# A change to a kernel

A Trainium2 kernel in raw Bass. Each change is traced through the code before it is run; then its result is given, and at the end why.

## The inputs

From the reference program:

~~~python
D_MODEL = 1024
BATCH = 1
SEQ = 512
DEPTH = 2
F_WIDTH = D_MODEL
F_GROUP_DIM = 128
F_GROUPS = F_WIDTH // F_GROUP_DIM
RET_HEADS = 4
RET_DK = D_MODEL // RET_HEADS
RET_DV = D_MODEL // RET_HEADS
RET_QK = RET_HEADS * RET_DK
RET_V = RET_HEADS * RET_DV
CHUNK = 128
ROPE_BASE = 10000.0
DECAY_OFFSET_FWD = 0.0
DECAY_OFFSET_BWD = 0.5
D_FF = 2816
CONV_WIDTH = 3
N_MOD = 6
EPS = 1e-6
IN_SIZES = (F_WIDTH, RET_QK, RET_QK, RET_V, RET_V, D_MODEL, D_MODEL)
D_IN = F_WIDTH + 2 * RET_QK + 2 * RET_V + 2 * D_MODEL
DEPTH_2 = 1
CTX_LEN = 256
GRID_W = 64
N_MOD_2 = 9
M_HEADS = 4
M_HD = 128
M_W = M_HEADS * M_HD
CONV_W = 3
POOL_WINDOWS = (2, 4, 8, 16)
POOL_GROUPS = len(POOL_WINDOWS)
POOL_W = 512
POOL_GW = POOL_W // POOL_GROUPS
MIX_W = M_W + POOL_W
M_COLS = 3 * M_W + 4 * M_HEADS
IN_COLS = M_COLS + POOL_W
_drawn_inputs = setup_inputs
def setup_inputs(seed=0):
    out = dict(first_inputs(seed))
    for name, value in second_inputs(seed + 1).items():
        if name != "x":
            out[name + "_2"] = value
    return out
def setup_inputs(seed=0):
    import zlib
    import numpy as np
    out = dict(_drawn_inputs(seed))
    spreads = {}
    factors = {'norm1_g': 6.387,
     'norm2_g': 5.009,
     'conv_b': 5.343,
     'conv_b_2': 3.691,
     'i_bias_2': 8.0,
     'head_norm_2': 4.978}
    for name, (base, spread) in spreads.items():
        noise = np.random.default_rng([zlib.crc32(name.encode()), seed]).standard_normal(out[name].shape)
        drawn = base * np.exp(spread * noise) if base else spread * noise
        out[name] = __import__('jax').numpy.asarray(drawn.astype(out[name].dtype))
    for name, factor in factors.items():
        out[name] = (out[name] * factor).astype(out[name].dtype)
    return out
~~~

## The kernel

This version passes the check below. Parts that the changes do not touch are left out, as marked.

~~~python
from contextlib import ExitStack
import numpy as np
import concourse.bass as bass
from concourse import mybir
F32 = mybir.dt.float32
F32R = mybir.dt.float32r
ALU = mybir.AluOpType
ACT = mybir.ActivationFunctionType
S = 512
C = 256
D = 1024
DT = 8
FF = 2816
NH = 4
EPS = 1e-6
GATE_ROWS = 36
# ... lines 17 to 19 left out
NSLOT = 18
# ... lines 21 to 28 left out
MODS = [("ada", 0, v, t) for t in range(8) for v in (1, 0)] + \
# ... lines 30 to 39 left out
    def __init__(self, name, sem, plan, step=1):
        self.name, self.sem, self.step, self.n = name, sem, step, 0
        self.dry = plan.dry
        self.value = {} if plan.dry else plan.values[name]
        plan.values[name] = self.value
    def up(self, *names):
        self.n += self.step
        for name in names:
            self.value[name] = self.n
        return self.step
# ... lines 50 to 55 left out
    def wait_ge(self, signal, *name):
        value = signal.at(name)
        if self.passed.get(signal.name, 0) < value:
            self.passed[signal.name] = value
            self.e.wait_ge(signal.sem, value)
# ... lines 61 to 63 left out
        self.freed = [None] * size
        self.place = {} if plan.dry else plan.places[name]
        plan.places[name] = self.place
    def wait(self, lane, i):
        if self.freed[i] is not None:
            signal, was = self.freed[i]
            lane.wait_ge(signal, *was)
    def hand(self, i, signal, *freed):
        self.freed[i] = (signal, freed)
    def take(self, lane, name, signal, *freed):
        i = self.n % self.size
        self.n += 1
        self.wait(lane, i)
        before = self.freed[i]
        self.freed[i] = (signal, freed)
        self.place[name] = i, before and (before[0].name, before[1])
        return i
    def put(self, lane, i, name, signal, *freed):
        self.wait(lane, i)
        self.freed[i] = (signal, freed)
        self.place[name] = i, None
        return i
    def of(self, *name):
        return self.place[name][0] if name in self.place else 0
    def before(self, *name):
        return self.place[name][1] if name in self.place else None
# ... lines 90 to 98 left out
        which, l, v, t = MODS[m]
# ... lines 100 to 115 left out
        for _ in range(2 if self.d == 0 else 1):
# ... lines 117 to 128 left out
        some, of = self.pace
# ... lines 130 to 137 left out
def program(nc, ws, wm, xT, cT, params, cond, consts, max_rows, out, plan):
    dry, chunks, upto = plan.dry, plan.chunks, plan.upto
    signals = {}
    ctx = ExitStack()
    with ctx:
        def signal(name, step=1):
            signals[name] = Signal(name, ctx.enter_context(nc.semaphore(f"s_{name}")), plan, step)
# ... lines 145 to 147 left out
        mm = signal("mm")
        whi, hi, ev, sq = (signal(n) for n in ("whi", "hi", "ev", "sq"))
        wlo, lo, dv, ssq, modv = (signal(n) for n in ("wlo", "lo", "dv", "ssq", "modv"))
        plo, pssq, power, padd, pw = (signal(n) for n in ("plo", "pssq", "pow", "padd", "pw"))
# ... lines 152 to 156 left out
        par_in, cond_in, idn_in, dft_in, c_in, rope_in, sel_in, mask_in, stored = (
# ... lines 158 to 161 left out
        HH = sb("HH", [128, DT, S], F32R)
        HL = sb("HL", [128, DT, S], F32R)
        GH = sb("GH", [128, NSLOT, S], F32R)
        GL = sb("GL", [128, NSLOT, S], F32R)
# ... lines 166 to 169 left out
        SCR = sb("SCR", [128, 7, S])
        SSQ = sb("SSQ", [128, S])
        PAR = sb("PAR", [128, NP])
        MOD = sb("MOD", [128, 2, 48])
# ... lines 174 to 178 left out
        IDN = sb("IDN", [128, 128])
# ... lines 180 to 183 left out
        TAB = sb("TAB", [128, 2048])
        MASK = TAB[:, 0:896]
        ROPE = [TAB[:, 896:1408], TAB[:, 1408:1920]]
        TRI = [TAB[:, 1024:1152], TAB[:, 1152:1280]]
# ... lines 188 to 194 left out
        GC = sb("GC", [128, 10, GATE_ROWS])
        DV = sb("DV", [128, 8])
# ... lines 197 to 203 left out
        PS = [ctx.enter_context(nc.psum_tensor(f"ps{i}", [128, S], F32)) for i in range(8)]
        STAT, DEN = PS[6], PS[7]
# ... lines 206 to 219 stand in the diff
            return PS[banks.of(*name)]
        def par(name, i, n=1):
# ... lines 222 to 244 left out
        def spans(c, d):
            j = c - 2
            return (0, S) if c < 2 else ((128 * j, S) if d == 0 else (0, 128 * (j + 1)))
# ... lines 248 to 251 left out
        def maximum(h, d):
            return Z[:, 4 + 2 * (h % 2) + d, :]
        def max_landed(h, d):
            return max_in[2 * (h % 2) + d], "mx", h, d
# ... lines 256 to 280 left out
        def folded_weights(i):
            name, l, _, q = chunks[i][0]
# ... lines 283 to 287 left out
        def reciprocal(g):
            return (SCR[:, 5, :], SCR[:, 6, :], SSQ[:, :], TAB[:, 1280:1792])[g]
# ... lines 290 to 296 stand in the diff
        n += 1
        for h in range(NH):
# ... lines 299 to 308 left out
        WEIGHED = {}
        n = 0
        for h in range(NH):
            for c in range(6):
                for d in range(2):
# ... lines 314 to 319 stand in the diff
            def block(*specs):
                if cur["used"] + len(specs) > 8:
# ... lines 322 to 335 left out
            def mm3(o, wh, wl, mh, ml, start, stop, **more):
                e.matmul(o, wh, mh, start=start, stop=False, **more)
                e.matmul(o, wh, ml, start=False, stop=False, **more)
                return e.matmul(o, wl, mh, start=False, stop=stop, **more)
# ... lines 340 to 404 left out
            def stat_free():
                if stat["free"]:
                    s, name = stat["free"]
                    pe.wait_ge(s, *name)
# ... lines 409 to 432 left out
            def spread(col, t):
                return e.matmul(STAT[:, t * 128:t * 128 + 128], col.to_broadcast([128, 128]), IDN[:, :], start=True, stop=True)
            def rms_last(k, n, freed_by, *freed):
                pe.wait_ge(power, k)
                pe.wait_ge(idn_in, "idn")
                for t in range(n // 128):
                    inst = spread(V4[:, 4 + t:5 + t], t)
                done(inst, ("bc", k))
                stat["free"] = (freed_by, freed)
# ... lines 442 to 566 left out
                def sums(h):
                    rms_first(("r", l, h), S, 1, 1)
# ... lines 569 to 608 left out
                def up(c):
                    p = take_bank(("up", l, c), dv, "up", l, c)
                    lin(("up", l, c), 8, lambda k: ("ffn_up", l, k * 128, c * 128), hx, p[:, :])
# ... lines 612 to 776 left out
            pe.wait_ge(lo, "h", ("an", 1, 1), 7)
# ... lines 778 to 803 left out
            def columns_of_gates():
# ... lines 805 to 807 left out
                for c in range(10):
                    src = T3[:, c * 128:c * 128 + 128] if c < 6 else T1[:, (c - 4) * 128:(c - 3) * 128]
# ... lines 810 to 812 left out
            def sums_bank(h, d):
                if h == 1:
# ... lines 815 to 821 stand in the diff
                for c in range(4):
                    inst = mm3(pu[c][:, :], HH[:, k, c * 128:c * 128 + 128], HL[:, k, c * 128:c * 128 + 128], wh, wl, k == 0, k == 7)
# ... lines 824 to 829 left out
            output_gate(3)
            qk_w = {}
# ... lines 832 to 838 stand in the diff
                    pe.wait_ge(dv, *SCORE_OF[n - 2], 1)
                return PS[4 + n % 2]
            def q_and_k(h, which, P):
                a0 = h * 768
                if h == 0:
                    qk_w["wk"] = held(min(which, 1))
                elif which < 2:
                    qk_w["wk"] = block(("w_q" if which == 0 else "w_k", h, 0, 0))
                n, cols = (S, slice(a0 + 256, a0 + 768)) if which < 2 else (C, slice(a0, a0 + 256))
                inst = mm3(P[:, 0:n], *qk_w["wk"], UH[:, cols], UL[:, cols], True, True)
                if h:
                    ended(inst, ("qk", h, which))
                else:
                    done(inst, ("qk", h, which), *([("w", cur["n"])] if which == 0 else []))
            def scores(h, c):
                P = score_bank("sc", h, c)
# ... lines 855 to 862 stand in the diff
                        pe.wait_ge(modv, "m", len(MODS) - 1)
                    else:
# ... lines 865 to 877 stand in the diff
                    done(inst, ("sum", h, c, d))
            def denominators(h):
# ... lines 880 to 885 left out
            def head_sums(h):
                pe.wait_ge(sq, "hn", h)
                stat_free()
                for t in range(4):
                    inst = e.matmul(STAT[:, t:t + 1], SSQ[:, t * 128:t * 128 + 128], OC[:, 2:3], start=True, stop=True)
# ... lines 891 to 901 stand in the diff
                p = PS[banks.put(pe, g % 2, ("pm", g), dv, "pm", g)]
                for t in range(4):
                    ph, _ = block(*[("poolm", g, t * 128, q * 128) for q in range(4)])
# ... lines 905 to 910 left out
            def pool_out(g):
                p = PS[banks.put(pe, 2 + g % 2, ("po", g), lo, "po", g)]
                pe.wait_ge(lo, "pm", g)
                done(mm3(p[:, :], *held(2 + g), *hx(g % 2), True, True), ("po", g))
# ... lines 915 to 918 left out
            pool_mean(1)
            close()
# ... lines 921 to 934 stand in the diff
                    if k == 0:
                        if nn < 2:
                            pe.wait_ge(dv, "nrm", NH - 2, nn)
                        elif nn < 4:
                            pe.wait_ge(dv, *SCORE_OF[max(SCORE_OF) - (1 if (max(SCORE_OF) % 2) != nn % 2 else 0)], 1)
                        else:
                            pe.wait_ge(dv, "nrm", NH - 1, nn - 4)
                    pe.wait_ge(lo, *(("po", k - 4) if k > 3 else ("mix", k)))
# ... lines 943 to 945 left out
                        ended(inst, ("wo", nn))
                    elif cur["used"] == 8:
# ... lines 948 to 984 stand in the diff
            early((2, 0), (2, 1), (2, 2))
            normalize(NH - 1, 1)
# ... lines 987 to 992 left out
            for nn in range(5, 8):
                if nn < 6:
                    pe.wait_ge(dv, "nrm", NH - 1, nn - 4)
# ... lines 996 to 1006 left out
        def scalar(e):
            act = Lane(e)
            at = {"w": 0}
            def weights(name=None, ahead=AHEAD):
                want = -1 if name is None else upto.get(name, -1)
                while at["w"] <= min(want + ahead, len(chunks) - 1):
                    i = at["w"]
                    src, wh, _ = low_stage(i)
# ... lines 1015 to 1019 left out
                    of = folded_weights(i)
                    if of:
                        act.wait_ge(pw, "wsum", *of)
                        e.activation(wh[:, 0:512], SD("wsum", *of), ACT.Copy)
                        e.activation(wh[:, 512:1024], src[:, 512:1024], ACT.Copy).then_inc(whi.sem, whi.up(("w", i)))
# ... lines 1025 to 1036 left out
            def mod_work(m, d):
                which, l, v, d = MODS[m]
# ... lines 1039 to 1044 left out
            def high(dst, src, *name, **more):
                e.activation(dst, src, ACT.Identity if "bias" in more else ACT.Copy, **more).then_inc(hi.sem, hi.up(name))
            def take(name, freed_by, *freed):
                return SCR[:, sa.take(act, name, freed_by, *freed), :]
# ... lines 1049 to 1052 left out
                    e.activation(SSQ[:, 0:n], src, ACT.Square).then_inc(sq.sem, sq.up(("sq", k, t)))
                else:
                    T = take(("sq", k, t), *((mm, "ss", k) if k in IN_TURN and t == (1 if k[0] == "r" else 7) else added_by(k, t)))
                    e.activation(T[:, 0:n], src, ACT.Square).then_inc(sq.sem, sq.up(("sq", k, t)))
# ... lines 1057 to 1386 left out
            def last_gate():
                act.wait_ge(mm, "og", 3)
                e.activation(Z[:, 3, :], bank("og", 3)[:, :], ACT.Exp, scale=-1.0).then_inc(ev.sem, ev.up(("og", 3)))
# ... lines 1390 to 1408 left out
            e.activation(T2, T2, ACT.Ln, bias=1.0).then_inc(ev.sem, ev.up(("a3",)))
            for h in range(NH):
                weights(("uc", h))
                parts = (("ux", S, h * 768 + 256), ("uc", C, h * 768))
                for part, (name, n, a) in enumerate(parts):
                    T = take((name, h), lo, "u", h, part)[:, 0:n]
                    act.wait_ge(mm, "uc", h)
                    e.activation(T, bank(name, h)[:, 0:n], ACT.Identity, scale=par("cw2", 4 + h),
                                 bias=par("cb2", h)).then_inc(ev.sem, ev.up((name, h)))
# ... lines 1418 to 1429 left out
            def running_max(h, d):
                if h < 2:
                    act.wait_ge(max_out, "rows")
                    act.wait_ge(padd, "out+", ("ao", 0, 0), 6)
                else:
                    act.wait_ge(ev, "e", h - 2, 5, d)
                    act.wait_ge(dv, "g1", h - 2, 5, d)
                s = max_in[2 * (h % 2) + d]
                e.dma_start(maximum(h, d), max_rows[4 * d + h:4 * d + h + 1, :].to_broadcast([128, S])).then_inc(
                    s.sem, s.up(("mx", h, d)))
# ... lines 1440 to 1443 left out
            act.wait_ge(dv, "gct")
            act.wait_ge(mm, "tr")
            e.activation(GC[:, 6:10, :].rearrange("p a b -> p (a b)"), STAT[:, 216:360], ACT.Exp,
                         scale=-1.0).then_inc(ev.sem, ev.up(("fc",)))
            for h in range(2):
# ... lines 1449 to 1456 stand in the diff
                if which < 2:
                    n, dst = S, GH[:, 12 + which, :]
                else:
                    n, dst = C, UH[:, h * 768:h * 768 + 256]
                if which:
                    high(dst, P[:, 0:n], "qk", h, which, scale=128.0 ** -0.5)
                else:
# ... lines 1464 to 1498 stand in the diff
                    act.wait_ge(mm, "dt", h - 1)
# ... lines 1500 to 1513 stand in the diff
            def pool_mean(g):
                act.wait_ge(dv, "pm", g)
                act.wait_ge(mm, *(("po", g - 2) if g >= 2 else ("og", 3)))
                high(HH[:, g % 2, :], reciprocal(g), "pm", g)
            def pool_out(g):
# ... lines 1519 to 1525 stand in the diff
                high(GH[:, 14 + c, :], bank("pu", c)[:, :], "pu", c)
            last_gate()
            weights(("pm", 1), ahead=1)
            pool_mean(0)
# ... lines 1530 to 1568 stand in the diff
            for nn in range(8):
                weights(("wo", nn))
# ... lines 1571 to 1574 left out
                e.activation(Z[:, nn, :], PS[WOB[nn]][:, :], ACT.Copy).then_inc(ev.sem, ev.up(("wo", nn)))
# ... lines 1576 to 1584 left out
        def vector(e):
            dve = Lane(e)
            at = {"w": 0}
            def weights(name=None, ahead=AHEAD):
                want = -1 if name is None else upto.get(name, -1)
                while at["w"] <= min(want + ahead, len(chunks) - 1):
                    i = at["w"]
                    src, wh, wl = low_stage(i)
                    of = folded_weights(i)
                    if chunks[i][0][0] == "poolm":
                        if split_done(i)[0] is wlo:
                            dve.wait_ge(landed[i % NS], "w", i)
                            dve.wait_ge(mm, "w", i - NW)
                            e.tensor_copy(wh, src).then_inc(wlo.sem, wlo.up(("w", i)))
                    elif of:
# ... lines 1600 to 1602 left out
                        e.tensor_tensor(wl[:, 512:1024], src[:, 512:1024], wh[:, 512:1024].bitcast(F32), ALU.subtract).then_inc(
# ... lines 1604 to 1613 left out
            def mod_work(m, d):
                which, l, v, t = MODS[m]
# ... lines 1616 to 1618 left out
                if which == "ada":
                    dve.wait_ge(ev, "silu")
                    bias, res = par("adab", l * 48 + v * 8 + t), MOD[:, l, v * 8 + t:v * 8 + t + 1]
                else:
                    dve.wait_ge(ev, "cond", d)
                    bias, res = par("bmod", v * 16 + 2 * t + d), MOD2[:, v * 8 + t, d:d + 1]
# ... lines 1625 to 1639 left out
            def made(inst, *name):
                inst.then_inc(dv.sem, dv.up(name))
            def take(name, freed_by, *freed):
                return SCR[:, 4 + sd.take(dve, name, freed_by, *freed), :]
            def low(dst, src, high_part, *name):
                dve.wait_ge(hi, *name)
                e.tensor_tensor(dst, src, high_part.bitcast(F32), ALU.subtract).then_inc(lo.sem, lo.up(name))
# ... lines 1647 to 1655 left out
                e.tensor_tensor(SSQ[:, 0:n], SSQ[:, 0:n], SA("sq", k, t)[:, 0:n], ALU.add).then_inc(
                    ssq.sem, ssq.up(("sum", k, t)))
# ... lines 1658 to 1660 left out
                e.tensor_tensor(A[:, 0:n], A[:, 0:n], SA("sq", k, t + 1)[:, 0:n], ALU.add).then_inc(
                    ssq.sem, ssq.up(("pair", k, t)))
            def rms_first(k, n):
                nt = n // 128
                dve.wait_ge(mm, "ss", k)
                if NORMS.index(k):
                    dve.wait_ge(power, NORMS[NORMS.index(k) - 1])
                sums = DEN if k in TILE_SUMS else STAT
                made(e.tensor_scalar(V4[:, 0:nt], sums[:, 0:nt], EPS, None, ALU.add), "eps", k)
# ... lines 1670 to 1693 left out
            def token_mix(l):
# ... lines 1695 to 1787 left out
                for n in range(8):
# ... lines 1789 to 1791 left out
                    A, B = bank("ya", l, n), SA("yb", l, n)
# ... lines 1793 to 1800 left out
                def part_a(h):
                    for w in range(2):
# ... lines 1803 to 1807 left out
                        B = take(("ropeB", l, h, w, 0), dv, "rot", l, h, w, 0)
                        As = [take(("ropeA", l, h, w, half), lo, "qk", l, h, w, half) for half in range(2)]
                        for half, A in enumerate(As):
                            if half:
                                B = take(("ropeB", l, h, w, 1), dv, "rot", l, h, w, 1)
# ... lines 1813 to 1898 left out
            def conv_ffn(l):
# ... lines 1900 to 1911 left out
                for half in range(2):
                    for jj in range(11):
# ... lines 1914 to 1928 left out
                        A, B = SA("up", l, j0), SA("up", l, 22 + j0)
# ... lines 1930 to 1941 left out
                        made(e.scalar_tensor_tensor(out=X[:, n, :], in0=bank("dn", l, half, n)[:, :],
                                                    scalar=MOD[:, l, 40 + n:41 + n], in1=X[:, n, :], op0=ALU.mult,
                                                    op1=ALU.add), "x", "dn", l, half, n)
# ... lines 1945 to 2168 left out
            weights(("tr",))
            dve.wait_ge(mm, "tr")
            made(e.tensor_copy(GC[:, 0:6, :].rearrange("p a b -> p (a b)"), STAT[:, 0:216]), "gct")
# ... lines 2172 to 2184 stand in the diff
                    n, dst = C, (UH[:, h * 768:h * 768 + 256], UL[:, h * 768:h * 768 + 256])
                if which:
                    low_of(dst[1], P[:, 0:n], dst[0], 128.0 ** -0.5, ALU.mult, "qk", h, which)
                else:
# ... lines 2189 to 2214 stand in the diff
                if h:
                    dve.wait_ge(mm, "nb", h - 1, 1)
                for d in range(2):
                    made(e.tensor_tensor(DV[:, 4 * d:4 * d + 4], STAT[:, d:8:2], GC[:, 6:10, 32 * d + h], ALU.max), "dmax", h)
                dve.wait_ge(dv, "dmax", h)
# ... lines 2220 to 2232 stand in the diff
                made(e.tensor_scalar(G, G, 1.0, 1e38, ALU.add, ALU.min), "og+1", i)
                dve.wait_ge(dv, "og+1", i)
                made(e.reciprocal(G, G), "og", 3)
            def head_norm(h):
                A = SN("dn", h, 0)
                dve.wait_ge(mm, "bc", ("hn", h))
                dve.wait_ge(sq, "hn", h)
                made(e.scalar_tensor_tensor(out=A, in0=A, scalar=par("hn", h), in1=STAT[:, :], op0=ALU.mult, op1=ALU.mult), "hn1", h)
# ... lines 2241 to 2247 stand in the diff
                dve.wait_ge(sel_in, "sel")
                made(e.tensor_tensor(T, bank("pm", g)[:, :], T, ALU.mult), "pm", g)
            def pool_low(g):
                low(HL[:, g % 2, :], reciprocal(g), HH[:, g % 2, :], "pm", g)
            def pool_out(g):
                low_of(HL[:, 4 + g, :], bank("po", g)[:, :], HH[:, 4 + g, :], par("ps", g), ALU.mult, "po", g)
# ... lines 2254 to 2256 left out
            weights(("pm", 1), ahead=1)
            pool_low(0)
# ... lines 2259 to 2305 stand in the diff
                weights(("wo", nn))
                if nn > 4:
# ... lines 2308 to 2316 left out
        def gpsimd(e):
# ... lines 2318 to 2325 left out
            def add_square(k, t):
                pool.wait_ge(sq, "sq", k, t)
# ... lines 2328 to 2330 left out
                e.tensor_tensor(SSQ[:, :], SSQ[:, :], SA("sq", k, t), ALU.add).then_inc(pssq.sem, pssq.up(("sum", k, t)))
            def out_one(j, col, n, xt, t):
# ... lines 2333 to 2335 left out
                e.tensor_tensor(xt(t), xt(t), T, ALU.add).then_inc(padd.sem, padd.up(("out+", k, t)))
# ... lines 2337 to 2340 left out
            def low(dst, src, high_part, *name):
                pool.wait_ge(hi, *name)
                e.tensor_tensor(dst, src, high_part.bitcast(F32), ALU.subtract).then_inc(plo.sem, plo.up(name))
# ... lines 2344 to 2346 left out
            def weight_sums(l, n):
                i = upto["yf", l, n]
                w = stage[:, i % NS, :]
                before = sd.before("wsum", l, n)
# ... lines 2351 to 2421 left out
            root(("an", 1, 1), C)
            def weighed_low(h, c):
# ... lines 2424 to 2430 stand in the diff
                    if c == 3 and h:
                        root(("hn", h - 1), S)
# ... lines 2433 to 2436 left out
        def sync(e):
# ... lines 2438 to 2452 left out
            for m in range(6):
                mod_load(m)
                if m == 1:
                    e.dma_start(IDN[:, :], consts[:, 0:128]).then_inc(idn_in.sem, idn_in.up(("idn",)))
# ... lines 2457 to 2473 left out
                    e.dma_start(TAB[:, 1024:1280], consts[:, 4992:5248]).then_inc(sel_in.sem, sel_in.up(("sel",)))
                    for g in range(4):
                        e.dma_start(reciprocal(g), consts[:, 5248 + 512 * g:5760 + 512 * g]).then_inc(sel_in.sem, sel_in.up(("sel",)))
# ... lines 2477 to 2482 left out
        EARLY = [6, 2]
# ... lines 2484 to 2496 left out
        TILE_SUMS = {("an", 2, 0)}
# ... lines 2498 to 2555 left out
def kernel(x, c, norm1_g, norm2_g, ada_w, ada_b, w_in, w_fourier, w_ret, w_out, ffn_up, conv_w, conv_b,
# ... lines 2557 to 2561 left out
    A = lambda a: np.ascontiguousarray(a)
# ... lines 2563 to 2567 left out
    P = np.zeros((128, NP), np.float32)
    def put(name, a, at=0):
        a = A(a)
        P[:, PCOLS[name] + at:PCOLS[name] + at + a.shape[1]] = a
# ... lines 2572 to 2594 left out
    src = {"w_in": A(w_in), "w_rows": A(wf[:, :, :64]).reshape(2, 512, 1024), "w_mirror": mirror.reshape(2, 512, 1024),
           "w_middle": middle, "w_ret": A(w_ret), "w_out": A(w_out), "ffn_up": A(ffn_up),
           "ffn_down": A(ffn_down), "ada_w": A(ada_w), "w_mod": A(w_mod_2), "ffn_w_in": A(ffn_w_in_2)[0],
           "ffn_w_out": A(ffn_w_out_2)[0], "w_in2": A(w_in_2), "w_out2": A(w_out_2), "w_q": A(w_q_2)[0],
           "w_k": A(w_k_2)[0], "pool_w": A(pool_w_2)[0], "gate": gate[None], "dft": dft[None], "poolm": poolm}
# ... lines 2600 to 2609 left out
    plan = Plan()
    build(plan)
    plan.dry = False
# ... lines 2613 to 2620 left out
    for i, (which, l, v, t) in enumerate(MODS):
# ... lines 2622 to 2631 left out
~~~

## The check

Each version is built for the chip and then run in the instruction-level simulator with its race detector on. The run must end, and the outputs must be finite and agree with the reference within bounds. A version can fail by a data race, a semaphore race, a deadlock, NaN or inf, wrong values, a read of memory that it has not written, or a refusal by the build. The simulator fills memory that was never written with NaN and refuses most reads of bytes that still belong to an earlier tile.

## Change 1, to the kernel above

~~~diff
--- before.py
+++ after.py
@@ -206,14 +206,11 @@
         banks = Ring("banks", 6, plan)
         sa = Ring("sa", 4, plan)
         sd = Ring("sd", 3, plan)
-        sw = Ring("sw", 5, plan)
         sn = Ring("sn", 2, plan)
         def SA(*name):
             return SCR[:, sa.of(*name), :]
         def SD(*name):
             return SCR[:, 4 + sd.of(*name), :]
-        def SW(*name):
-            return SCR[:, sw.of(*name), :]
         def SN(*name):
             return SCR[:, 5 + sn.of(*name), :]
         def bank(*name):
@@ -290,7 +287,7 @@
         WOB = [0, 1, 4, 5, 2, 3, 0, 1]
         SCORES = {}
         n = 0
-        for w in range(3):
+        for w in range(2):
             SCORES["qk", 0, w] = n
             n += 1
         SCORES["sc", 0, 0] = n
@@ -314,6 +311,16 @@
                     WEIGHED[h, c, d] = n
                     n += 1
         WEIGHED_OF = {n: name for name, n in WEIGHED.items()}
+        def weights_of(h, c, d):
+            return SCR[:, WEIGHED[h, c, d] % 5, :]
+        def weights_free(lane, h, c, d):
+            n = WEIGHED[h, c, d]
+            if n < 5:
+                lane.wait_ge(lo, "u", NH - 1, 1)
+            else:
+                lane.wait_ge(plo, "e", *WEIGHED_OF[n - 5])
+        def sums_of(h, d):
+            return PS[2 * (h % 2) + d]
         def tensor(e):
             pe = Lane(e)
             cur = {"n": -1, "used": 8}
@@ -815,7 +822,7 @@
                     banks.wait(pe, 2 + d)
                 elif h > 1:
                     pe.wait_ge(dv, "nrm", h - 2, d)
-                return PS[2 * (h % 2) + d]
+                return sums_of(h, d)
             pu = [take_bank(("pu", c), lo, "pu", c) for c in range(4)]
             for k in range(8):
                 wh, wl = block(*[("w_in2", 0, k * 128, 1552 + q * 128) for q in range(4)])
@@ -832,7 +839,7 @@
             def score_bank(*name):
                 n = SCORES[name]
                 if n < 2:
-                    banks.wait(pe, 4 + n % 2)
+                    banks.wait(pe, 4 + n)
                 elif SCORE_OF[n - 2][0] == "qk":
                     pe.wait_ge(lo, *SCORE_OF[n - 2])
                 else:
@@ -855,8 +862,8 @@
                 if c == 0:
                     pe.wait_ge(lo, "qk", h, 2)
                 done(mm3(P[:, :], *keys(h, c), *slot(12), True, True), ("sc", h, c))
-            def sums(h, c):
-                if c == 0:
+            def sums(h, c, *directions):
+                if c == 0 and 0 in directions:
                     if h == 0:
                         for d in range(2):
                             banks.wait(pe, d)
@@ -865,13 +872,13 @@
                         pe.wait_ge(lo, "qk", h, 0)
                         sums_bank(h, 1)
                         pe.wait_ge(ev, "den", h - 1)
-                for d in range(2):
+                for d in directions:
                     a, b = spans(c, d)
                     es = WEIGHED[h, c, d] % 4
                     eh, el = GH[:, 14 + es, 0:b - a], GL[:, 14 + es, 0:b - a]
                     va = GH[:, 6 + c, h * 128:h * 128 + 128], GL[:, 6 + c, h * 128:h * 128 + 128]
                     pe.wait_ge(plo, "e", h, c, d)
-                    mm3(PS[2 * (h % 2) + d][:, a:b], *va, eh, el, c == 0, c == 5)
+                    mm3(sums_of(h, d)[:, a:b], *va, eh, el, c == 0, c == 5)
                     e.matmul(DEN[0:2, a:b], ROW[:, d, :], eh, start=c == 0 and d == 0, stop=False, skip_group_check=True)
                     inst = e.matmul(DEN[0:2, a:b], ROW[:, d, :], el, start=False, stop=c == 5 and d == 1,
                                     skip_group_check=True)
@@ -891,11 +898,11 @@
                 done(inst, ("ss", ("hn", h)))
             def normalize(h, d):
                 pe.wait_ge(dv, "dinv", h)
-                stat_free()
+                pe.wait_ge(ev, "cp", h, d)
                 for t in range(4):
-                    inst = spread(DV[:, 4 * d + t:4 * d + t + 1], t)
+                    inst = e.matmul(sums_of(h, d)[:, t * 128:t * 128 + 128],
+                                    DV[:, 4 * d + t:4 * d + t + 1].to_broadcast([128, 128]), IDN[:, :], start=True, stop=True)
                 done(inst, ("nb", h, d))
-                stat["free"] = (ev, ("nb", h, d))
             def pool_mean(g):
                 if g == 0:
                     pe.wait_ge(lo, "pu", 3)
@@ -921,14 +928,15 @@
             block(("w_q", 0, 0, 0), ("w_k", 0, 0, 0), *[("pool_w", g, 0, 0) for g in range(4)])
             close()
             q_and_k(0, 0, score_bank("qk", 0, 0))
+            q_and_k(0, 1, score_bank("qk", 0, 1))
+            q_and_k(0, 2, PS[banks.put(pe, 3, ("qk", 0, 2), lo, "qk", 0, 2)])
             pool_mean(2)
             pool_out(0)
-            q_and_k(0, 1, score_bank("qk", 0, 1))
-            q_and_k(0, 2, score_bank("qk", 0, 2))
+            scores(0, 0)
             pool_mean(3)
+            scores(0, 1)
             pool_out(1)
             pool_out(2)
-            scores(0, 0)
             def early(*units):
                 for nn, k in units:
                     p = PS[WOB[nn]]
@@ -948,37 +956,53 @@
                         ended(inst)
                     upto[("early", nn, k)] = cur["n"]
             beside = [(nn, k) for nn in range(2) for k in (0, 1, 4, 5, 6, 7)]
+            def beside_sums(i):
+                early(*beside[2 * i:2 * i + 2])
             for h in range(NH):
                 more = h + 1 < NH
-                for c in range(5):
-                    scores(h, c + 1)
-                    if h == 0 and c == 1:
-                        pool_out(3)
-                    if c < 2 and h:
-                        normalize(h - 1, c)
-                    if c >= 2 and not more:
-                        early(*beside[2 * c - 4:2 * c - 2])
-                    if c:
-                        sums(h, c - 1)
-                    if c == 3 and h:
-                        head_sums(h - 1)
-                    elif c == 4 and h:
-                        rms_last(("hn", h - 1), S, dv, "hn1", h - 1)
+                if h:
+                    scores(h, 1)
+                    normalize(h - 1, 0)
+                    normalize(h - 1, 1)
+                scores(h, 2)
+                if h == 0:
+                    pool_out(3)
+                sums(h, 0, 0)
+                scores(h, 3)
+                sums(h, 0, 1)
+                sums(h, 1, 0)
+                if h:
+                    head_sums(h - 1)
+                sums(h, 1, 1)
+                if not more:
+                    beside_sums(0)
+                scores(h, 4)
+                scores(h, 5)
+                sums(h, 2, 0, 1)
                 if more:
                     q_and_k(h + 1, 0, sums_bank(h + 1, 0))
                 else:
-                    early(*beside[6:8])
-                sums(h, 4)
+                    beside_sums(1)
+                sums(h, 3, 0)
+                if h:
+                    rms_last(("hn", h - 1), S, dv, "hn1", h - 1)
+                sums(h, 3, 1)
                 if more:
                     q_and_k(h + 1, 1, score_bank("qk", h + 1, 1))
+                else:
+                    beside_sums(2)
+                    beside_sums(3)
+                sums(h, 4, 0)
+                if more:
                     q_and_k(h + 1, 2, score_bank("qk", h + 1, 2))
                 else:
-                    early(*beside[8:10])
-                sums(h, 5)
+                    beside_sums(4)
+                sums(h, 4, 1)
+                if not more:
+                    beside_sums(5)
+                sums(h, 5, 0, 1)
                 if more:
                     scores(h + 1, 0)
-                else:
-                    early(*beside[10:12])
                 denominators(h)
             early((0, 2), (1, 2))
             normalize(NH - 1, 0)
@@ -1449,8 +1473,6 @@
                 for d in range(2):
                     running_max(h, d)
             def q_and_k(h, which, P):
-                if h:
-                    weights(("qk", h, which))
                 act.wait_ge(mm, "qk", h, which)
                 if h:
                     act.wait_ge(mm, "sc", h - 1, 5)
@@ -1464,35 +1486,34 @@
                     high(dst, P[:, 0:n], "qk", h, which)
             def score_bank(*name):
                 return PS[4 + SCORES[name] % 2]
-            def exponents(h, c):
-                for d in range(2):
-                    a, b = spans(c, d)
-                    n = b - a
-                    T = SW("e", h, c, d)[:, 0:n]
-                    src = maximum(h, d)[:, a:b]
-                    g = GC[:, c, 32 * d + h:32 * d + h + 1]
-                    dd, rest = slice(0, 0), slice(0, n)
-                    if c >= 2:
-                        dd, rest = (slice(0, 128), slice(128, n)) if d == 0 else (slice(n - 128, n), slice(0, n - 128))
-                    before = sw.before("e", h, c, d)
-                    if before:
-                        act.wait_ge(signals[before[0]], *before[1])
+            def diagonal(c, d, n):
+                if c < 2:
+                    return slice(0, 0), slice(0, n)
+                return (slice(0, 128), slice(128, n)) if d == 0 else (slice(n - 128, n), slice(0, n - 128))
+            def exponents(h, c, d):
+                a, b = spans(c, d)
+                _, rest = diagonal(c, d, b - a)
+                if rest.stop > rest.start:
+                    weights_free(act, h, c, d)
                     act.wait_ge(*max_landed(h, d))
-                    if rest.stop > rest.start:
-                        act.wait_ge(dv, "gct")
-                        inst = e.activation(T[:, rest], src[:, rest], ACT.Exp, scale=-1.0, bias=g)
-                        inst.then_inc(ev.sem, ev.up(("e", h, c, d)))
-                    if c >= 2:
-                        act.wait_ge(dv, "g1", h, c, d)
-                        e.activation(T[:, dd], T[:, dd], ACT.Exp, scale=-1.0).then_inc(ev.sem, ev.up(("e", h, c, d)))
-            def weigh(h, c):
-                for d in range(2):
-                    a, b = spans(c, d)
-                    n = WEIGHED[h, c, d]
-                    act.wait_ge(dv, "sc", h, c, d)
-                    if n >= 4:
-                        act.wait_ge(mm, "sum", *WEIGHED_OF[n - 4])
-                    high(GH[:, 14 + n % 4, 0:b - a], SW("e", h, c, d)[:, 0:b - a], "e", h, c, d)
+                    act.wait_ge(dv, "gct")
+                    e.activation(weights_of(h, c, d)[:, rest], maximum(h, d)[:, a:b][:, rest], ACT.Exp, scale=-1.0,
+                                 bias=GC[:, c, 32 * d + h:32 * d + h + 1]).then_inc(ev.sem, ev.up(("e", h, c, d)))
+            def masked_exponents(h, c, d):
+                a, b = spans(c, d)
+                dd, _ = diagonal(c, d, b - a)
+                T = weights_of(h, c, d)
+                act.wait_ge(dv, "g1", h, c, d)
+                e.activation(T[:, dd], T[:, dd], ACT.Exp, scale=-1.0).then_inc(ev.sem, ev.up(("e", h, c, d)))
+            def weigh(h, c, d):
+                a, b = spans(c, d)
+                n = WEIGHED[h, c, d]
+                act.wait_ge(dv, "sc", h, c, d)
+                if n >= 4:
+                    act.wait_ge(mm, "sum", *WEIGHED_OF[n - 4])
+                else:
+                    act.wait_ge(mm, "pm", 3)
+                high(GH[:, 14 + n % 4, 0:b - a], weights_of(h, c, d)[:, 0:b - a], "e", h, c, d)
             def denominators(h):
                 act.wait_ge(mm, "sum", h, 5, 1)
                 if h:
@@ -1500,14 +1521,14 @@
                 e.activation(DR, DEN[0:2, :], ACT.Abs).then_inc(ev.sem, ev.up(("den", h)))
             for i in range(2):
                 sn.hand(i, lo, "pm", i)
-            def normalize(h, d):
-                act.wait_ge(mm, "nb", h, d)
+            def sums_out(h, d):
+                act.wait_ge(mm, "sum", h, 5, 1)
                 T = SCR[:, 5 + sn.take(act, ("dn", h, d), *((lo, "mix", h) if d == 0 else (dv, "hh", h))), :]
-                e.activation(T, STAT[:, :], ACT.Copy).then_inc(ev.sem, ev.up(("nb", h, d)))
-                if d:
-                    act.wait_ge(dv, "hh", h)
-                    act.wait_ge(mm, "ss", ("hn", h - 1) if h else ("an", 1, 1))
-                    e.activation(SSQ[:, :], SN("dn", h, 0), ACT.Square).then_inc(sq.sem, sq.up(("hn", h)))
+                e.activation(T, sums_of(h, d)[:, :], ACT.Copy).then_inc(ev.sem, ev.up(("cp", h, d)))
+            def head_squares(h):
+                act.wait_ge(dv, "hh", h)
+                act.wait_ge(mm, "ss", ("hn", h - 1) if h else ("an", 1, 1))
+                e.activation(SSQ[:, :], SN("dn", h, 0), ACT.Square).then_inc(sq.sem, sq.up(("hn", h)))
             def head_norm(h):
                 act.wait_ge(dv, "hn2", h)
                 high(HH[:, h, :], SN("dn", h, 0), "mix", h)
@@ -1519,7 +1540,8 @@
                 act.wait_ge(mm, "po", g)
                 high(HH[:, 4 + g, :], bank("po", g)[:, :], "po", g, scale=par("ps", g))
             weights(("tr",), ahead=3)
-            exponents(0, 0)
+            exponents(0, 0, 0)
+            exponents(0, 0, 1)
             weights(("pu",))
             act.wait_ge(mm, "pu")
             for c in range(4):
@@ -1530,39 +1552,76 @@
             weights(("pm", 2), ahead=-1)
             pool_mean(1)
             q_and_k(0, 0, score_bank("qk", 0, 0))
+            q_and_k(0, 2, PS[3])
+            q_and_k(0, 1, score_bank("qk", 0, 1))
             weights(("pm", 3), ahead=-1)
             pool_mean(2)
             pool_out(0)
-            q_and_k(0, 1, score_bank("qk", 0, 1))
-            q_and_k(0, 2, score_bank("qk", 0, 2))
+            exponents(0, 1, 0)
+            exponents(0, 1, 1)
+            weigh(0, 0, 0)
             pool_mean(3)
+            weigh(0, 0, 1)
+            pool_out(1)
             for h in range(NH):
                 more = h + 1 < NH
-                for c in range(5):
-                    exponents(h, c + 1)
-                    weigh(h, c)
-                    if c < 2 and h:
-                        normalize(h - 1, c)
-                    elif 2 <= c < 4 and h and more:
-                        running_max(h + 1, c - 2)
-                    if c == 4 and h:
-                        head_norm(h - 1)
-                    if h == 0 and c < 2:
-                        for g in ((1, 2), (3,))[c]:
-                            pool_out(g)
-                    elif h == 0 and c < 4:
-                        weights(("po", 3), ahead=c - 1)
-                weigh(h, 5)
+                if h:
+                    exponents(h, 1, 0)
+                    weigh(h, 0, 0)
+                    exponents(h, 1, 1)
+                    weigh(h, 0, 1)
+                exponents(h, 2, 0)
+                weigh(h, 1, 0)
+                exponents(h, 2, 1)
+                masked_exponents(h, 2, 0)
+                masked_exponents(h, 2, 1)
+                weigh(h, 1, 1)
+                if h == 0:
+                    pool_out(2)
+                exponents(h, 3, 0)
+                if h:
+                    head_squares(h - 1)
+                exponents(h, 3, 1)
+                if h == 0:
+                    pool_out(3)
+                weigh(h, 2, 0)
+                masked_exponents(h, 3, 0)
+                masked_exponents(h, 3, 1)
+                weigh(h, 2, 1)
                 if more:
-                    q_and_k(h + 1, 0, PS[2 * ((h + 1) % 2)])
+                    weights(("po", 3), ahead=h + 1)
+                weigh(h, 3, 0)
+                exponents(h, 4, 0)
+                weigh(h, 3, 1)
+                exponents(h, 4, 1)
+                masked_exponents(h, 4, 0)
+                masked_exponents(h, 4, 1)
+                masked_exponents(h, 5, 0)
+                exponents(h, 5, 1)
+                weigh(h, 4, 0)
+                masked_exponents(h, 5, 1)
+                weigh(h, 4, 1)
+                if 0 < h < NH - 1:
+                    for d in range(2):
+                        running_max(h + 1, d)
+                if more:
+                    q_and_k(h + 1, 0, sums_of(h + 1, 0))
+                weigh(h, 5, 0)
+                weigh(h, 5, 1)
+                if more:
                     q_and_k(h + 1, 1, score_bank("qk", h + 1, 1))
                     q_and_k(h + 1, 2, score_bank("qk", h + 1, 2))
-                    exponents(h + 1, 0)
+                    exponents(h + 1, 0, 0)
+                if h:
+                    head_norm(h - 1)
+                if more:
+                    exponents(h + 1, 0, 1)
                 denominators(h)
+                sums_out(h, 0)
+                sums_out(h, 1)
             weights(("early", 1, 7), ahead=2)
-            for d in range(2):
-                normalize(NH - 1, d)
             weights(("early", 2, 7))
+            head_squares(NH - 1)
             head_norm(NH - 1)
             for i in range(4):
                 sa.hand(i, lo, "mix", NH - 1)
@@ -2172,13 +2231,7 @@
             weights(("pu",))
             for c in range(4):
                 low(GL[:, 14 + c, :], bank("pu", c)[:, :], GH[:, 14 + c, :], "pu", c)
-            for i in range(5):
-                sw.hand(i, lo, "u", NH - 1, 1)
-            def take_wide(name, freed_by, *freed):
-                return SCR[:, sw.take(dve, name, freed_by, *freed), :]
             def q_and_k(h, which, P):
-                if h:
-                    weights(("qk", h, which))
                 if which < 2:
                     n, dst = S, slot(12 + which)
                 else:
@@ -2189,26 +2242,23 @@
                     low(dst[1], P[:, 0:n], dst[0], "qk", h, which)
             def score_bank(*name):
                 return PS[4 + SCORES[name] % 2]
-            def exponents(h, c):
-                for d in range(2):
-                    a, b = spans(c, d)
-                    n = b - a
-                    T = take_wide(("e", h, c, d), plo, "e", h, c, d)[:, 0:n]
-                    if c >= 2:
-                        dd = slice(0, 128) if d == 0 else slice(n - 128, n)
-                        dve.wait_ge(*max_landed(h, d))
-                        dve.wait_ge(dv, "gct")
-                        dve.wait_ge(sel_in, "sel")
-                        made(e.scalar_tensor_tensor(out=T[:, dd], in0=maximum(h, d)[:, a:b][:, dd],
-                                                    scalar=GC[:, c, 32 * d + h:32 * d + h + 1], in1=TRI[d],
-                                                    op0=ALU.subtract, op1=ALU.max), "g1", h, c, d)
-            def weigh(h, c):
-                for d in range(2):
-                    a, b = spans(c, d)
-                    T = SW("e", h, c, d)[:, 0:b - a]
-                    dve.wait_ge(ev, "e", h, c, d)
-                    dve.wait_ge(mm, "sc", h, c)
-                    made(e.tensor_tensor(T, score_bank("sc", h, c)[:, a:b], T, ALU.mult), "sc", h, c, d)
+            def masked(h, c, d):
+                a, b = spans(c, d)
+                n = b - a
+                dd = slice(0, 128) if d == 0 else slice(n - 128, n)
+                weights_free(dve, h, c, d)
+                dve.wait_ge(*max_landed(h, d))
+                dve.wait_ge(dv, "gct")
+                dve.wait_ge(sel_in, "sel")
+                made(e.scalar_tensor_tensor(out=weights_of(h, c, d)[:, dd], in0=maximum(h, d)[:, a:b][:, dd],
+                                            scalar=GC[:, c, 32 * d + h:32 * d + h + 1], in1=TRI[d],
+                                            op0=ALU.subtract, op1=ALU.max), "g1", h, c, d)
+            def weigh(h, c, d):
+                a, b = spans(c, d)
+                T = weights_of(h, c, d)[:, 0:b - a]
+                dve.wait_ge(ev, "e", h, c, d)
+                dve.wait_ge(mm, "sc", h, c)
+                made(e.tensor_tensor(T, score_bank("sc", h, c)[:, a:b], T, ALU.mult), "sc", h, c, d)
             def denominators(h):
                 dve.wait_ge(ev, "fc")
                 dve.wait_ge(mm, "dt", h)
@@ -2220,13 +2270,13 @@
                 made(e.reciprocal(DV[:, :], DV[:, :]), "dinv", h)
             def normalize(h, d):
                 T = SN("dn", h, d)
-                dve.wait_ge(ev, "nb", h, d)
-                dve.wait_ge(mm, "sum", h, 5, 1)
-                made(e.tensor_tensor(T, PS[2 * (h % 2) + d][:, :], T, ALU.mult), "nrm", h, d)
-                if d:
-                    A = SN("dn", h, 0)
-                    dve.wait_ge(dv, "nrm", h, 1)
-                    made(e.tensor_tensor(A, A, T, ALU.add), "hh", h)
+                dve.wait_ge(mm, "nb", h, d)
+                made(e.tensor_tensor(T, sums_of(h, d)[:, :], T, ALU.mult), "nrm", h, d)
+            def both_directions(h):
+                A = SN("dn", h, 0)
+                dve.wait_ge(dv, "nrm", h, 0)
+                dve.wait_ge(dv, "nrm", h, 1)
+                made(e.tensor_tensor(A, A, SN("dn", h, 1), ALU.add), "hh", h)
             def last_gate(i):
                 G = Z[:, 3, i * 128:i * 128 + 128]
                 dve.wait_ge(ev, "og", 3)
@@ -2241,7 +2291,8 @@
                 dve.wait_ge(dv, "hn1", h)
                 dve.wait_ge(*((ev, "og", h) if h < 3 else (dv, "og", h)))
                 made(e.tensor_tensor(A, A, Z[:, h, :], ALU.mult), "hn2", h)
-                low(HL[:, h, :], A, HH[:, h, :], "mix", h)
+            def head_low(h):
+                low(HL[:, h, :], SN("dn", h, 0), HH[:, h, :], "mix", h)
             def pool_mean(g):
                 T = reciprocal(g)
                 dve.wait_ge(mm, "pm", g)
@@ -2259,47 +2310,77 @@
             pool_mean(1)
             weights(("pm", 2), ahead=0)
             q_and_k(0, 0, score_bank("qk", 0, 0))
+            q_and_k(0, 2, PS[3])
+            q_and_k(0, 1, score_bank("qk", 0, 1))
             pool_low(1)
+            weights(("pm", 3), ahead=0)
             pool_mean(2)
-            weights(("pm", 3), ahead=0)
             pool_out(0)
             pool_low(2)
-            q_and_k(0, 1, score_bank("qk", 0, 1))
-            q_and_k(0, 2, score_bank("qk", 0, 2))
+            weigh(0, 0, 0)
+            weigh(0, 0, 1)
             pool_mean(3)
+            weigh(0, 1, 0)
+            weigh(0, 1, 1)
             pool_low(3)
-            exponents(0, 0)
+            pool_out(1)
             for h in range(NH):
                 more = h + 1 < NH
-                for c in range(5):
-                    exponents(h, c + 1)
-                    if h == 0 and c > 2:
-                        weights(("po", 3), ahead=c - 2)
-                    weigh(h, c)
-                    if c < 2 and h:
-                        normalize(h - 1, c)
-                    elif c < 4 and 0 < h < 3:
-                        last_gate(2 * h + c - 4)
-                    if c == 3 and h:
-                        rms_first(("hn", h - 1), S)
-                    elif c == 4 and h:
-                        head_norm(h - 1)
-                    if h == 0 and c < 2:
-                        for g in ((1, 2), (3,))[c]:
-                            pool_out(g)
-                weigh(h, 5)
+                if h:
+                    weigh(h, 0, 0)
+                    weigh(h, 0, 1)
+                masked(h, 2, 0)
+                if h:
+                    weigh(h, 1, 0)
+                    weigh(h, 1, 1)
+                    normalize(h - 1, 0)
+                masked(h, 2, 1)
+                if h:
+                    normalize(h - 1, 1)
+                    both_directions(h - 1)
+                else:
+                    pool_out(2)
+                weigh(h, 2, 0)
+                weigh(h, 2, 1)
+                masked(h, 3, 0)
+                masked(h, 3, 1)
+                if h == 0:
+                    pool_out(3)
                 if more:
-                    q_and_k(h + 1, 0, PS[2 * ((h + 1) % 2)])
+                    weights(("po", 3), ahead=h + 1)
+                weigh(h, 3, 0)
+                weigh(h, 3, 1)
+                masked(h, 4, 0)
+                masked(h, 4, 1)
+                masked(h, 5, 0)
+                if h:
+                    rms_first(("hn", h - 1), S)
+                if 0 < h < NH - 1:
+                    last_gate(2 * h - 2)
+                weigh(h, 4, 0)
+                masked(h, 5, 1)
+                weigh(h, 4, 1)
+                weigh(h, 5, 0)
+                weigh(h, 5, 1)
+                if h:
+                    head_norm(h - 1)
+                if more:
                     q_and_k(h + 1, 1, score_bank("qk", h + 1, 1))
                     q_and_k(h + 1, 2, score_bank("qk", h + 1, 2))
-                    exponents(h + 1, 0)
+                    q_and_k(h + 1, 0, sums_of(h + 1, 0))
+                if h:
+                    head_low(h - 1)
+                if 0 < h < NH - 1:
+                    last_gate(2 * h - 1)
                 denominators(h)
             weights(("early", 1, 7), ahead=2)
             for d in range(2):
                 normalize(NH - 1, d)
+            both_directions(NH - 1)
             weights(("early", 2, 7))
             rms_first(("hn", NH - 1), S)
             head_norm(NH - 1)
+            head_low(NH - 1)
             for i in range(3):
                 sd.hand(i, lo, "mix", NH - 1)
             for nn in range(8):
@@ -2424,7 +2505,7 @@
                 for d in range(2):
                     a, b = spans(c, d)
                     es = 14 + WEIGHED[h, c, d] % 4
-                    low(GL[:, es, 0:b - a], SW("e", h, c, d)[:, 0:b - a], GH[:, es, 0:b - a], "e", h, c, d)
+                    low(GL[:, es, 0:b - a], weights_of(h, c, d)[:, 0:b - a], GH[:, es, 0:b - a], "e", h, c, d)
             for h in range(NH):
                 for c in range(6):
                     weighed_low(h, c)
~~~

### Trace

1. The hunks, in order.
 - Ring `sw` and `SW` go away.
 - `SCORES` starts with two `qk` entries instead of three.
 - `weights_of`, `weights_free` and `sums_of` appear (SCR slots 0-4, banks 0-3).
 - PE: `sums` takes directions. `normalize` spreads DV into the sums bank after `ev "cp"` instead of into STAT. `("qk",0,2)` moves to bank 3. The head loop is unrolled with a new order.
 - ACT: exponents split into plain and masked parts, `sums_out` and `head_squares` replace `normalize`, new order, weight prefetch moved.
 - DVE: `masked`, per-direction `weigh`, `both_directions`, `head_low`, new order, including the order of the three `q_and_k` calls.
 - Pool: `SW` becomes `weights_of`.

2. Slots. WEIGHED numbers run h, c, d, so head 0 has n = 0..11 and slot n % 5. The first five wait for `lo, "u", NH-1, 1`, which is what the removed `sw.hand` gave. Later ones wait for `plo, "e"` of n-5. Pool's `low` waits for `hi "e"`, which waits for `dv "sc"`, so the plo count covers every earlier reader of the slot. Both ACT's plain part and DVE's masked part call `weights_free`. Closed by that helper.

3. Do the two halves of a weight meet properly? For c=2, d=0 the span is 0..512, diagonal 0..128, rest 128..512. For c=2, d=1 the rest is empty and `exponents` does nothing. For c=5, d=0 the span is 128 wide with an empty rest, and its `exponents` call is indeed omitted. For c=5, d=1 the rest is 0..384, and `exponents(h, 5, 1)` precedes `masked_exponents(h, 5, 1)`. The last `ev.up(("e", h, c, d))` is therefore the masked one wherever there is one, and DVE's `weigh` waits for that value.

4. Can the slots deadlock in head 0? ACT n=6 waits for plo of n=1, weighed before the loop. n=8 waits for n=3, weighed as `weigh(0,1,1)` before. DVE n=10 (`masked(0,5,0)`) waits for n=5, which ACT weighs ahead of its `weigh(h,3,0)` from a product DVE already made. n=11 on ACT waits for n=6, weighed just before. ACT's `weigh(0,2,0)` (n=4) waits for the sum of n=0, which PE issues after `scores(0,2)` and `pool_out(3)`. PE's `pool_out(3)` needs bank 3 freed by `lo "po",1`, already in DVE's preamble. No cycle.

5. Bank numbers. `qk 0 0`=0, `qk 0 1`=1, `sc 0 0`=2, `sc 0 1`=3. The lines filling the rest of SCORES are left out; PE's call order gives `sc 0 5`=7, `qk 1 1`=8, `qk 1 2`=9, `sc 1 0`=10, up to `sc 3 5`=31. For output block nn=2 (bank 4) the formula picks 31-1=30, bank 4; for nn=3 it picks 31, bank 5. Consistent.

6. Bank 3 for `("qk", 0, 2)`: `banks.put` waits for its former owner and records `lo "qk",0,2`. `pool_out(1)` puts bank 3 afterwards and waits for that. Closed by `put`.

7. Sums bank reuse. ACT copies it into SN (`cp`), PE waits for `ev "cp"`, then writes the spread into the same bank, then DVE waits for `mm "nb"` and multiplies. The next owner waits for `dv "nrm", h-2, d`. Each `spread` write has start=True and nothing accumulates across them, so the cleared written-bits do no harm. VectorE reads one PSUM and one SBUF tensor, which is legal. `both_directions` waits for both `nrm` counts.

8. STAT no longer serves `normalize`; `head_sums` still calls `stat_free`. DV is protected by `dve.wait_ge(mm, "nb", h - 1, 1)`.

9. Now the q/k order in head 0. DVE makes qk 0, 2, 1. `scores(0,0)` has n=2, so it waits for `lo` of SCORE_OF[0]=`qk 0 0`, then `lo "qk",0,2`. It reads the context keys and slot 12, so it is covered. `scores(0,1)` has n=3 and waits for `lo "qk",0,1`, before `scores(0,2)` is issued. Head 0 closes.

10. For h+1 = 1 the DVE order is `q_and_k(h + 1, 1, ...)`, `q_and_k(h + 1, 2, ...)`, `q_and_k(h + 1, 0, ...)`. Formerly it was 0, 1, 2. Let the lo value of `qk 1 1` be v: then `qk 1 2` is v+1 and `qk 1 0` is v+2. For which 0 the destination is `slot(12)`, so DVE writes GL[:,12,:] with the increment to v+2.

11. Which wait guards PE's read? `scores(1,0)` has n=10; SCORE_OF[8] is `qk 1 1`, giving a wait for v. Then `if c == 0: pe.wait_ge(lo, "qk", h, 2)` gives v+1. The next line is `mm3(P[:, :], *keys(h, c), *slot(12), True, True)`, whose second matmul moves GL[:,12,:]. Nothing demands v+2. The wait `pe.wait_ge(lo, "qk", h, 0)` stands in `sums`, at c == 0, and `sums(1,0,0)` comes after `scores(1,0)`, `(1,1)` and `(1,2)`.

12. Does another path order it? PE's waits just before are `plo "e", 0, 5, d`; Pool got those from hi "e", and ACT from `dv "sc",0,5,d`, which DVE made before all three q/k lows. The `hi` half is ordered: ACT makes qk 1 0 before qk 1 2, and DVE's low for 2 waits on that later hi. The `lo` half has no path. `Lane.passed` cannot help, as no earlier PE wait on `lo` reaches v+2. The engines run independently, so PE may read GL slot 12 while DVE writes it. The same happens for heads 2 and 3.

13. Remaining places. Prefetch `weights(("po", 3), ahead=h + 1)` follows `pool_out(3)` on both ACT and DVE and gives one further chunk per head. NW is left out, so this cannot be counted fully; the older code prefetched at least as far. Pool's root after c=3 needs `rms_first`, which DVE reaches after waiting only for plo of c=2. Nothing blocks.

14. Weighing. The missing order between DVE's `low(... "qk", 1, 0)` and PE's `scores(1,0)` exists on every schedule, and a race detector sees it even if the timing is lucky. Stale GL values would also make finite wrong values, but the race is met first. No deadlock was found before it. The forecast is a data race on GL slot 12.

Verdict before the run: it fails with a data race (chance of passing: 4 in 100).

### Result

The version failed with a data race.

~~~text
RaceCondition: Single-core race (core 0)
READ(GL) without proper synchronization with prior op WRITE(GL) which is DVE instruction #2294, but this READ is only synchronized with DVE instructions through #2293.
Prior Instruction I-25489 : DVE TensorTensor out=[dt.float32r@GL_set+6144:[[9216, 128], [1, 512]]] in=[dt.float32@ps2_set:[[512, 128], [1, 512]], dt.float32@GH_set+6144:[[9216, 128], [1, 512]]] op=AluOpType.subtract  update:S[s_lo]++1
Current Instruction I-13608 :  PE Matmult out=[dt.float32@ps4_set:[[512, 128], [1, 512]]] in=[dt.float32r@GL_set+6144:[[9216, 128], [1, 512]], dt.float32r@GH_set+768:[[9216, 128], [1, 128]]] start_tensor_calc=False stop_tensor_calc=False tile_size=(128, 128) tile_position=(0, 0) 
~~~

## Trying a fix

Steps 10 to 12 found it. `GL_set+6144` is slot 12 (12 × 512), `ps2` is `sums_of(1, 0)`, `ps4` the bank of `scores(1, 0)`. DVE #2294 is `qk 1 0`; PE's waits reach only #2293, `qk 1 2`. The repair adds the missing wait in `scores`, which serves every head and keeps the new order.

~~~diff
--- before.py
+++ after.py
@@ -862,4 +862,5 @@
                 if c == 0:
                     pe.wait_ge(lo, "qk", h, 2)
+                    pe.wait_ge(lo, "qk", h, 0)
                 done(mm3(P[:, :], *keys(h, c), *slot(12), True, True), ("sc", h, c))
             def sums(h, c, *directions):
~~~

PE now asks for the `lo` of both operands before `scores(h, 0)`, whichever DVE makes last. In head 0 the second wait is already passed. In later heads PE has issued the projection earlier, and DVE's low needs nothing from `scores(h + 1, 0)`, so no cycle appears. The main risk is a second fault after this point, such as weight prefetch in head 3, where left-out lines hide the count. The printed slot and bank waits hold, so passing is likelier than not. Chance of passing: 83 in 100.

The patched version passed the check.

The pass confirms that ordering `scores(h, 0)` after the low of `("qk", h, 0)` removes the race in the simulator, and that the prefetch in head 3 blocks nothing there; the patched version was not run on a chip. The patch cures the fault and keeps the new DVE order. It gives up only a start before an operand is ready. The later wait for the same event in `sums` is now redundant. No other printed place needs mending.

## Why change 1 failed

The rule comes from the code: where one engine's compute instructions raise a semaphore by 1 each, as DVE's raise `lo` here, a wait for at least a count covers the increments up to that count and none after it. The order 0, 1, 2 on DVE had let the wait for which 2 cover which 0, and the change took that cover away. The Trainium skill's overview says that engines run in parallel unless a semaphore orders them, so a chip could read stale low parts.

The trace in hindsight. The forecast was right. Steps 10 to 12 decided it, by counting `lo` as v, v+1, v+2.

Step 1: "The head loop is unrolled" is inexact; `for h in range(NH)` stays, and the loop over c inside it is written out.

Step 4: "n=11 on ACT waits for n=6, weighed just before" is false; six ACT calls stand between `weigh(h, 3, 0)` and `exponents(h, 5, 1)`. The order still holds.

Step 13: "after waiting only for plo of c=2" is right for the waits on `plo`, since `masked(h, 5, 0)` waits for the weight of c=2, but it leaves out other waits: before `rms_first`, `weigh(h, 3, d)` waits on `ev` and `mm`, and `rms_first` waits for `mm "ss"`.

Step 5 rested on left-out SCORES lines, step 12's `hi` claim on the left-out `low_of`, and step 13's prefetch on left-out constants. The patched version's pass settles the open deadlock doubts for the simulator.

To carry over. When a change reorders the increments of one counting semaphore, list every wait that names one event but relies on it to cover others, and check that each needed event still counts no higher than the awaited value or is ordered by another wait.
